# A change to a kernel

A Trainium2 kernel in Tile. Each change is traced through the code before it is run; then its result is given, and at the end why.

## The inputs

From the reference program:

~~~python
D_MODEL = 1024
BATCH = 1
SEQ = 512
DEPTH = 2
DEC_BATCH = 1
DEC_SEQ = 1024
PAST_LEN = 128
N_HEADS = 8
N_KV_HEADS = 2
HEAD_DIM = 64
ATT_WIDTH = N_HEADS * HEAD_DIM
KV_WIDTH = N_KV_HEADS * HEAD_DIM
WINDOW = 128
BLOCK = 128
ROPE_DIM = HEAD_DIM // 4
ROPE_THETA = 500000.0
F_GROUPS = 4
F_GROUP_DIM = 128
F_WIDTH = F_GROUPS * F_GROUP_DIM
PLE_DIM = 256
EPS = 1e-6
SPLITS = [ATT_WIDTH, KV_WIDTH, KV_WIDTH, ATT_WIDTH, F_WIDTH, F_WIDTH, D_MODEL, D_MODEL]
IN_WIDTH = sum(SPLITS)
SPLIT_IDX = list(np.cumsum(SPLITS)[:-1])
kernel_name = "hybrid_window_gqa_fnet_gated_encoder"
_drawn_inputs = setup_inputs
def setup_inputs(seed: int = 0) -> dict:
    key = jax.random.key(seed)
    ks = jax.random.split(key, 16)
    f32 = jnp.float32
    nrm = lambda k, shape, scale: jax.random.normal(k, shape, f32) * scale
    return {
        "x_prompt": nrm(ks[0], (BATCH, SEQ, D_MODEL), 1.0),
        "x_sample": nrm(ks[1], (DEC_BATCH, DEC_SEQ, D_MODEL), 1.0),
        "p_prompt": nrm(ks[2], (DEPTH, BATCH, SEQ, PLE_DIM), 1.0),
        "p_sample": nrm(ks[3], (DEPTH, DEC_BATCH, DEC_SEQ, PLE_DIM), 1.0),
        "ln1": 1.0 + nrm(ks[4], (DEPTH, D_MODEL), 0.01),
        "w_in": nrm(ks[5], (DEPTH, D_MODEL, IN_WIDTH), D_MODEL ** -0.5),
        "sink": nrm(ks[6], (DEPTH, N_HEADS), 0.5),
        "w_fmix": nrm(ks[7], (DEPTH, F_GROUPS, F_GROUP_DIM, F_GROUP_DIM), F_GROUP_DIM ** -0.5),
        "w_ao": nrm(ks[8], (DEPTH, ATT_WIDTH, D_MODEL), ATT_WIDTH ** -0.5),
        "w_fo": nrm(ks[9], (DEPTH, F_WIDTH, D_MODEL), F_WIDTH ** -0.5),
        "w_out": nrm(ks[10], (DEPTH, D_MODEL, D_MODEL), 0.5 * D_MODEL ** -0.5),
        "w_pe": nrm(ks[11], (DEPTH, PLE_DIM, D_MODEL), 0.5 * PLE_DIM ** -0.5),
        "ln_pg": 1.0 + nrm(ks[12], (DEPTH, D_MODEL), 0.01),
        "w_pg": nrm(ks[13], (DEPTH, D_MODEL, D_MODEL), D_MODEL ** -0.5),
        "ln_f": 1.0 + nrm(ks[14], (D_MODEL,), 0.01),
    }
def setup_inputs(seed=0):
    import zlib
    import numpy as np
    out = dict(_drawn_inputs(seed))
    spreads = {}
    factors = {'ln1': 8.0, 'sink': 8.0, 'ln_pg': 8.0, 'ln_f': 5.745}
    for name, (base, spread) in spreads.items():
        noise = np.random.default_rng([zlib.crc32(name.encode()), seed]).standard_normal(out[name].shape)
        drawn = base * np.exp(spread * noise) if base else spread * noise
        out[name] = __import__('jax').numpy.asarray(drawn.astype(out[name].dtype))
    for name, factor in factors.items():
        out[name] = (out[name] * factor).astype(out[name].dtype)
    return out
~~~

## The kernel

This version passes the check below. Parts that the changes do not touch are left out, as marked.

~~~python
import math
from contextlib import ExitStack
import numpy as np
import concourse.bass as bass
import concourse.tile as tile
from concourse import mybir
from concourse._compat import with_exitstack
F32 = mybir.dt.float32
F32R = mybir.dt.float32r
I32 = mybir.dt.int32
AF = mybir.ActivationFunctionType
ALU = mybir.AluOpType
PSUM = bass.MemoryType.PSUM
DRAM = bass.MemoryType.DRAM
P = 128
D = 1024
KD = D // P
DEPTH = 2
T = 512
SEQS = ((0, 512, (0,)), (1, 1024, (1, 2)))
CHUNK_SEQ = (0, 1, 1)
CHUNK_POS = (0, 0, 512)
NCH = 3
# ... lines 24 to 31 stand in the diff
    nc = tc.nc
    V, S, G, PE, SY = nc.vector, nc.scalar, nc.gpsimd, nc.tensor, nc.sync
    cpool = ctx.enter_context(tc.tile_pool(name="const", bufs=1))
    sb = ctx.enter_context(tc.tile_pool(name="sb", bufs=1))
    ps = ctx.enter_context(tc.tile_pool(name="ps", bufs=1, space=PSUM))
    dr = ctx.enter_context(tc.tile_pool(name="dr", bufs=1, space=DRAM))
    count, turn = [0], [0]
    def nm(s):
        count[0] += 1
        return f"{s}{count[0]}"
    def sbt(shape, dt, tag, bufs=None):
        return sb.tile(shape, dt, tag=tag, name=nm(tag), bufs=bufs or BUFS[tag])
    def scr():
        return sbt([P, T], F32, "scr")
    def big(shape, dt=F32):
        return sbt(shape, dt, "act")
    def pst(tag):
        return ps.tile([P, T], F32, tag=tag, name=nm(tag), bufs=2)
    def mm_ps():
        turn[0] += 1
        return pst(("mm", "sc", "o")[turn[0] % 3])
    def dram(shape, name):
        return dr.tile(shape, F32, tag=name, name=name)
    def f(t):
        return t.bitcast(F32)
    def hi_lo(hi, lo, src, lo_eng):
        S.copy(hi, src)
        lo_eng.tensor_tensor(lo, src, f(hi), op=ALU.subtract)
    def halves(src, lo_eng):
        t = big([P, 2, T], F32R)
        hi_lo(t[:, 0, :], t[:, 1, :], src, lo_eng)
        return t
    def mm3_steps(out, ws, xs, each):
        n = len(ws)
        for i, ((wh, wl), (xh, xl)) in enumerate(zip(ws, xs)):
            PE.matmul(out, wh, xh, start=i == 0, stop=False)
            PE.matmul(out, wh, xl, start=False, stop=False)
            PE.matmul(out, wl, xh, start=False, stop=i == n - 1)
            if (i + 1) % each == 0 and i + 1 < n:
                yield
    def mm3(out, ws, xs):
        for _ in mm3_steps(out, ws, xs, len(ws)):
            pass
    def const(src, shape, name):
        t = cpool.tile(shape, F32, tag=name, name=name)
        SY.dma_start(t, src)
        return t
    ln_sb = const(ln, [P, 5, KD], "ln_sb")
    mean_sb = cpool.tile([P, 1], F32, tag="mean_sb", name="mean_sb")
    V.memset(mean_sb, 1.0 / D)
    ident_sb = cpool.tile([P, P], F32, tag="ident_sb", name="ident_sb")
    mask_sb = cpool.tile([P, 3 * P], F32, tag="mask_sb", name="mask_sb")
    sink_sb = cpool.tile([P, DEPTH, 8], F32, tag="sink_sb", name="sink_sb")
    nsink_sb = cpool.tile([P, DEPTH, 8], F32, tag="nsink_sb", name="nsink_sb")
    dftc_sb = cpool.tile([P, 2, 2, P], F32R, tag="dftc_sb", name="dftc_sb")
    alt_sb = cpool.tile([P, 2], F32R, tag="alt_sb", name="alt_sb")
    def late_constants():
        SY.dma_start(mask_sb, mask)
        SY.dma_start(sink_sb, sink.partition_broadcast(P))
        V.tensor_scalar_mul(nsink_sb, sink_sb, -1.0)
        raw = big([P, 2, P])
        SY.dma_start(raw, dftc)
        hi_lo(dftc_sb[:, :, 0, :], dftc_sb[:, :, 1, :], raw, V)
        raw = big([P, 2])
        SY.dma_start(raw, alt)
        V.tensor_copy(alt_sb, raw)
    H = [dram([KD, P, T], f"h{c}") for c in range(NCH)]
    Q = [dram([P, 8, T], f"q{c}") for c in range(NCH)]
    K = [dram([P, 2, 2, s[1]], f"k{s[0]}") for s in SEQS]
    VV = [dram([s[1] // P, P, 2 * P], f"v{s[0]}") for s in SEQS]
    U = [dram([4, P, s[1]], f"u{s[0]}") for s in SEQS]
    GU = [dram([8, P, T], f"gu{c}") for c in range(NCH)]
# ... lines 104 to 119 stand in the diff
    def tick():
        due = [e for e in late if e[0] <= 1]
        late[:] = [e for e in late if e[0] > 1]
        for e in late:
# ... lines 124 to 135 stand in the diff
        def add(self, h, eng=G):
            if self.acc is None:
                self.acc = sbt([P, T], F32, "acc")
                S.activation(self.acc, h, AF.Square)
            else:
                sq = scr()
                S.activation(sq, h, AF.Square)
                eng.tensor_tensor(self.acc, self.acc, sq, op=ALU.add)
        def stats(self):
            st = pst("misc")
            for j in range(4):
                PE.matmul(st[:, j : j + 1], self.acc[:, j * P : (j + 1) * P], mean_sb, start=True, stop=True)
            v, r, z = (sbt([P, 4], F32, "tiny") for _ in range(3))
            V.tensor_scalar(v, st[:, 0:4], EPS, None, op0=ALU.add)
            V.tensor_scalar(r.bitcast(I32), v.bitcast(I32), 1, None, op0=ALU.arith_shift_right)
            V.tensor_scalar(r.bitcast(I32), r.bitcast(I32), -1.0, float(0x5F3759DF), op0=ALU.mult, op1=ALU.add)
            for _ in range(3):
                V.scalar_tensor_tensor(z, r, -0.5, r, op0=ALU.mult, op1=ALU.mult)
                V.tensor_tensor(z, z, v, op=ALU.mult)
                V.scalar_tensor_tensor(r, z, 1.5, r, op0=ALU.add, op1=ALU.mult)
            self.r = r
        def scale(self):
            rb_ps, r = pst("misc"), self.r
            for j in range(4):
                PE.transpose(rb_ps[:, j * P : (j + 1) * P], r[:, j : j + 1].to_broadcast([P, P]), ident_sb)
# ... lines 161 to 186 stand in the diff
                PE.transpose(tp[:, j * P : (j + 1) * P], a[:, j * P : (j + 1) * P], ident_sb)
            t = big([P, 4, 4, 64], F32R)
            tv = tp.rearrange("p (j h d) -> p j h d", j=4, h=2)
            S.copy(t[:, :, 0:4:3, :], tv)
# ... lines 191 to 358 stand in the diff
            SY.dma_start(raw, p[l, c].rearrange("k p t -> p k t"))
            return raw
        ws, raws = {}, []
        for k in range(2):
            raws.append(big([P, 2, T]))
            SY.dma_start(raws[-1], w_pe[l, k].rearrange("p (i d) -> p i d", i=2))
        raw = load(0)
        yield
        yield
        for k in range(2):
            for i in range(2):
                ws[k, i] = halves(raws[k][:, i, :], G)
        yield
        for c in range(NCH):
            ts = [halves(raw[:, k, :], V) for k in range(2)]
            parts = [(t[:, 0, :], t[:, 1, :]) for t in ts]
            yield
            for m in range(KD):
                if m == 4 and c + 1 < NCH:
                    raw = load(c + 1)
                o = slice(m % 4 * P, m % 4 * P + P)
                out = pst("sc")
                mm3(out, [(ws[k, m // 4][:, 0, o], ws[k, m // 4][:, 1, o]) for k in range(2)], parts)
                a = scr()
# ... lines 383 to 390 stand in the diff
            return qb, max(qb - 1, 0), min(qb + 2, n_blocks)
        def load(u):
            c, b, kv = units[u]
            s, (qb, k0, k1) = CHUNK_SEQ[c], window(c, b)
            if kv == 0:
                q = big([P, 8, P], F32R)
                SY.dma_start(f(q), Q[c][:, :, b * P : (b + 1) * P])
                blocks[c, b] = dict(q=q)
            kw = big([P, 2, (k1 - k0) * P], F32R)
            SY.dma_start(f(kw), K[s][:, kv, :, k0 * P : k1 * P])
            blocks[c, b][kv] = dict(kw=kw)
            if kv == 0:
                vw = big([P, k1 - k0, 2 * P], F32R)
                SY.dma_start(f(vw), VV[s][k0:k1].rearrange("j p d -> p j d"))
                blocks[c, b]["vw"] = vw
        def scores(u):
            c, b, kv = units[u]
# ... lines 408 to 410 left out
            q, kw = blocks[c, b]["q"], blocks[c, b][kv]["kw"]
            mx, nmx, rs, es, rd = (sbt([P, 4], F32, "stat") for _ in range(5))
            probs = []
            for i in range(4):
                head = 4 * kv + i
                sc = pst("sc")
                for j in range(2):
                    PE.matmul(sc[:, :W], q[:, head, :], kw[:, j, :], start=j == 0, stop=j == 1)
                if i % 2 == 0:
                    t = big([P, 2, W])
                pr, e = t[:, i % 2, :], slice(i, i + 1)
# ... lines 422 to 436 left out
        def values(u):
            c, b, kv = units[u]
            _, k0, k1 = window(c, b)
# ... lines 440 to 446 left out
            ts = []
# ... lines 448 to 481 left out
    def fourier(l, s):
        n_tok, chunks = SEQS[s][1], SEQS[s][2]
        half, quart = n_tok // 2, n_tok // 4
        n = n_tok // 512
        norm, tabs = 1.0 / math.sqrt(n_tok * P), (tab0, tab1)
        def load(g):
            u = big([P, n_tok])
            SY.dma_start(u, U[s][g])
            return u
        def fold(u):
# ... lines 492 to 496 left out
            us = []
# ... lines 498 to 508 left out
        raws = [big([P, 2, n, quart]) for _ in range(2)]
        for i, raw in enumerate(raws):
# ... lines 511 to 513 left out
        wt = halves(wraw, V)
# ... lines 515 to 523 left out
        for raw in raws:
# ... lines 525 to 529 left out
        for g in range(4):
            gs = slice(g * P, (g + 1) * P)
            us, um = folded
# ... lines 533 to 566 left out
            acc = [pst("sc"), pst("sc"), pst("o"), pst("o")]
            for i in range(4):
# ... lines 569 to 576 left out
                yield
            po_sb = big([P, 3, quart + 1])
            pe_sb, s1, s2 = (po_sb[:, i, :] for i in range(3))
            qo_sb = big([P, 3, quart])
            qe_sb, t1, t2 = (qo_sb[:, i, :] for i in range(3))
            S.activation(pe_sb[:, 0:quart:2], acc[0][:, 0:quart:2], AF.Identity, bias=am[:, 0:1])
            S.activation(pe_sb[:, quart:], acc[0][:, quart : quart + 1], AF.Identity, bias=am[:, 0:1], scale=norm)
            S.activation(pe_sb[:, 1::2], acc[0][:, 1:quart:2], AF.Identity, bias=am[:, 1:2])
            S.copy(qe_sb, acc[2][:, :quart])
            V.tensor_tensor(s1[:, :quart], pe_sb[:, :quart], acc[1][:, :quart], op=ALU.add)
            V.tensor_tensor(s2[:, :quart], pe_sb[:, :quart], acc[1][:, :quart], op=ALU.subtract)
            V.tensor_copy(s1[:, quart:], pe_sb[:, quart:])
            V.tensor_tensor(t1, qe_sb, acc[3][:, :quart], op=ALU.add)
            V.tensor_tensor(t2, qe_sb, acc[3][:, :quart], op=ALU.subtract)
            o = big([P, n_tok])
            V.tensor_copy(o[:, 0:1], s1[:, 0:1])
            V.tensor_tensor(o[:, 1 : quart + 1], s1[:, 1:], t1, op=ALU.subtract)
            G.tensor_tensor(o[:, 3 * quart :], s1[:, quart:0:-1], t1[:, ::-1], op=ALU.add)
            V.tensor_tensor(o[:, quart + 1 : half], s2[:, quart - 1 : 0 : -1], t2[:, quart - 2 :: -1], op=ALU.add)
            V.tensor_copy(o[:, half : half + 1], s2[:, 0:1])
            G.tensor_tensor(o[:, half + 1 : 3 * quart], s2[:, 1:quart], t2[:, : quart - 1], op=ALU.subtract)
            yield
            for i, c in enumerate(chunks):
                gu = gus[i]
                oc = o[:, i * T : (i + 1) * T]
                G.tensor_tensor(gu, gu, oc, op=ALU.mult)
                SY.dma_start(FX[c][:, 4 + g, :], gu)
            yield
    def chain(*gens):
        for g in gens:
# ... lines 607 to 653 stand in the diff
    ang = np.arange(1024, dtype=f32)[:, None] * inv[None, :]
    cos, sin = np.cos(ang.astype(np.float64)).T, np.sin(ang.astype(np.float64)).T
    rope = np.zeros((2, P, 1024), np.float64)
    rope[0] = 1.0
    for r in (0, 64):
        rope[0, r : r + 8], rope[0, r + 8 : r + 16] = cos, cos
        rope[1, r : r + 8], rope[1, r + 8 : r + 16] = -sin, sin
    i = np.arange(P)
    mask = np.zeros((P, 3, P), f32)
    mask[:, 0] = np.where(i[None, :] >= i[:, None], 0.0, -1e30)
    mask[:, 2] = np.where(i[None, :] <= i[:, None], 0.0, -1e30)
    def cs(a, n, scale):
# ... lines 666 to 669 left out
        return c * scale, s * scale
    dftc = np.stack(cs(np.outer(i, i), P, 1.0), 1).astype(f32)
    def table(n_tok):
        n, quart = n_tok // 512, n_tok // 4
        out = np.zeros((P, 4, n, quart), np.float64)
        scale = 1.0 / math.sqrt(n_tok * P)
        for par in range(2):
            for t in range(n):
                j = 2 * (t * P + i) + par
                out[:, par, t] = cs(np.outer(j, np.arange(quart)), n_tok, scale)[0]
                out[:, 2 + par, t] = cs(np.outer(j, np.arange(1, quart + 1)), n_tok, scale)[1]
        return out.astype(f32)
    alt = np.stack([np.where(i % 2 == 0, 1.0, -1.0), np.zeros(P)], 1)
    return dict(
        rope=rope.astype(f32), ident=np.eye(P, dtype=f32), mask=mask.reshape(P, 3 * P), dftc=dftc,
        tab0=table(512), tab1=table(1024), alt=alt.astype(f32),
    )
def _columns():
    heads = [h for i in range(4) for h in (i, 4 + i)]
    perm = np.concatenate([np.arange(h * 64, h * 64 + 64) for h in heads])
    q, k, v, ga, uf, gf, mga, mgf = (int(z) for z in np.cumsum([0, 512, 128, 128, 512, 512, 512, 1024]))
    r = np.arange
    cols = [k + r(128), v + r(128), q + perm, ga + perm, uf + r(512), gf + r(512)]
# ... lines 693 to 695 left out
def kernel(**inputs):
    import concourse.bacc as bacc
    from concourse.bass_utils import run_bass_kernel_spmd
    a = {k: np.asarray(v) for k, v in inputs.items()}
    cols, perm = _columns()
    def chunks(prompt, sample):
        t = np.concatenate([prompt, sample], axis=-2)
        t = t.reshape(*t.shape[:-2], NCH, T, t.shape[-1] // P, P)
        return np.ascontiguousarray(np.moveaxis(t, -3, -1))
    def tiles(w):
        d, k, m = w.shape
        return np.ascontiguousarray(w.reshape(d, k // P, P, m // P, P).transpose(0, 3, 2, 1, 4))
    arrays = dict(
        x=chunks(a["x_prompt"][0], a["x_sample"][0]),
        p=chunks(a["p_prompt"][:, 0], a["p_sample"][:, 0]),
        w_in=tiles(a["w_in"][:, :, cols]),
        w_af=tiles(np.concatenate([a["w_ao"][:, perm], a["w_fo"]], axis=1)),
        w_out=tiles(a["w_out"]), w_pe=a["w_pe"].reshape(DEPTH, 2, P, D), w_pg=tiles(a["w_pg"]),
        w_fm=np.ascontiguousarray(a["w_fmix"].transpose(0, 2, 1, 3)),
        ln=np.ascontiguousarray(np.stack([a["ln1"][0], a["ln1"][1], a["ln_pg"][0], a["ln_pg"][1], a["ln_f"]])
                                .reshape(5, KD, P).transpose(2, 0, 1)),
# ... lines 717 to 723 stand in the diff
    args["y"] = nc.dram_tensor("out_y", (NCH, KD, P, T), F32, kind="ExternalOutput").ap()
    with tile.TileContext(nc) as tc:
        trunk(tc, **args)
    r = run_bass_kernel_spmd(nc, [{f"in_{k}": v for k, v in arrays.items()}], core_ids=[0])
    out = np.asarray(r.results[0]["out_y"])
    out = np.ascontiguousarray(np.moveaxis(out, -1, 1)).reshape(NCH * T, D)
    return out[None, :T], out[None, T:]
~~~

## The check

Each version is built for the chip and then run in the instruction-level simulator with its race detector on. The run must end, and the outputs must be finite and agree with the reference within bounds. A version can fail by a data race, a semaphore race, a deadlock, NaN or inf, wrong values, a read of memory that it has not written, or a refusal by the build. The simulator fills memory that was never written with NaN and refuses most reads of bytes that still belong to an earlier tile. Tile gives a tile its slot at its first write; tiles of one tag take their slots in the order in which the code first writes them, while other ready work may be reordered; a deadlock over slots is found when the kernel is built.

## Change 1, to the kernel above

~~~diff
--- before.py
+++ after.py
@@ -24,8 +24,8 @@
 EPS = 1e-6
 MT_K, MT_V, MT_Q, MT_GA, MT_U, MT_GF, MT_G = 0, 1, 2, 6, 10, 14, 18
 NMT = 34
-RATE, FOURIER, RATE_F = 1.2, 165, 1.1
-BUFS = dict(act=36, scr=9, raw=2, wsp=2, acc=3, rb=3, tiny=12, stat=20)
+PAIR = (1, 2)
+BUFS = dict(act=32, scr=9, raw=4, wt=4, wsp=9, acc=3, rb=3, tiny=12, stat=20)
 @with_exitstack
 def trunk(ctx: ExitStack, tc: tile.TileContext, x, p, w_in, w_af, w_out, w_pe, w_pg, w_fm,
           ln, sink, rope, ident, mask, dftc, tab0, tab1, alt, y):
@@ -104,16 +104,84 @@
     GT = [dram([2 * KD, P, T], f"gt{c}") for c in range(NCH)]
     FX = [dram([P, 8, T], f"fx{c}") for c in range(NCH)]
     PL = [dram([KD, P, T], f"pl{c}") for c in range(NCH)]
-    def load_w(src, pieces=((KD, G),)):
-        raw = sbt([P, KD, P], F32, "raw")
-        t = sbt([P, 2, KD, P], F32R, "wsp")
-        k = 0
-        for n, eng in pieces:
-            r = slice(k, k + n)
-            SY.dma_start(raw[:, r], src[:, r])
-            hi_lo(t[:, 0, r], t[:, 1, r], raw[:, r], eng)
-            k += n
-        return [(t[:, 0, i, :], t[:, 1, i, :]) for i in range(KD)]
+    def load_w(src, eng=G, ks=(0, 4)):
+        n = 4 * len(ks)
+        raw = sbt([P, n, P], F32, "raw")
+        SY.dma_start(raw, src[:, ks[0] : ks[0] + n])
+        out = []
+        for k in range(0, n, 4):
+            t = sbt([P, 2, 4, P], F32R, "wsp")
+            hi_lo(t[:, 0], t[:, 1], raw[:, k : k + 4], eng)
+            out += [(t[:, 0, i, :], t[:, 1, i, :]) for i in range(4)]
+        return out
+    class Pair:
+        ORDER = ("A11", "S2", "S1", "S3", "A12", "A22", "S4")
+        def __init__(self, src0, src1):
+            r0, r1 = (sbt([P, KD, P], F32, "raw") for _ in range(2))
+            SY.dma_start(r0, src0)
+            SY.dma_start(r1, src1)
+            self.a = dict(A11=r0[:, :4], A12=r0[:, 4:], A21=r1[:, :4], A22=r1[:, 4:])
+            self.w = {}
+        def prepare(self, i):
+            a, name = self.a, self.ORDER[i]
+            if i == 1:
+                for s in ("S1", "S2", "S3", "S4"):
+                    a[s] = sbt([P, 4, P], F32, "wt")
+                G.tensor_tensor(a["S1"], a["A21"], a["A22"], op=ALU.add)
+                G.tensor_tensor(a["S2"], a["S1"], a["A11"], op=ALU.subtract)
+                G.tensor_tensor(a["S3"], a["A11"], a["A21"], op=ALU.subtract)
+                G.tensor_tensor(a["S4"], a["A12"], a["S2"], op=ALU.subtract)
+            t = sbt([P, 2, 4, P], F32R, "wsp")
+            hi_lo(t[:, 0], t[:, 1], a[name], V if i % 2 else G)
+            self.w[name] = [(t[:, 0, k, :], t[:, 1, k, :]) for k in range(4)]
+        def all(self):
+            for i in range(7):
+                self.prepare(i)
+            return self
+        def steps(self, x, finish, following):
+            a, b, c = pst("mm"), pst("sc"), pst("o")
+            def product(bank, name, xs, first):
+                for k, ((wh, wl), (xh, xl)) in enumerate(zip(self.w[name], xs)):
+                    for n, (w, v) in enumerate(((wh, xh), (wh, xl), (wl, xh))):
+                        PE.matmul(bank, w, v, start=first and k == 0 and n == 0, stop=k == 3 and n == 2,
+                                  skip_group_check=True)
+            def prepare(i):
+                if following is not None:
+                    following.prepare(i)
+            product(a, "A11", x["B11"], True)
+            s1 = scr()
+            S.copy(s1, a)
+            prepare(0)
+            yield
+            product(b, "S2", x["T2"], True)
+            q = scr()
+            V.tensor_tensor(q, b, s1, op=ALU.add)
+            prepare(1)
+            yield
+            product(c, "S1", x["T1"], True)
+            prepare(2)
+            yield
+            product(b, "S3", x["T3"], False)
+            v = scr()
+            V.tensor_tensor(v, b, s1, op=ALU.add)
+            prepare(3)
+            yield
+            product(a, "A12", x["B21"], False)
+            finish(0, 0, a, False)
+            V.tensor_tensor(v, c, v, op=ALU.add)
+            finish(1, 1, v, True)
+            prepare(4)
+            yield
+            product(b, "A22", x["T4"], False)
+            V.tensor_tensor(s1, b, s1, op=ALU.add)
+            finish(1, 0, s1, True)
+            prepare(5)
+            yield
+            product(c, "S4", x["B22"], False)
+            V.tensor_tensor(q, c, q, op=ALU.add)
+            finish(0, 1, q, True)
+            prepare(6)
+            yield
     late = []
     def after(n, fn):
         late.append([n, fn])
@@ -124,12 +192,6 @@
             e[0] -= 1
         for _, fn in due:
             fn()
-    def split(h, gain, k):
-        t = big([P, 2, T], F32R)
-        g = ln_sb[:, gain, k : k + 1]
-        S.activation(t[:, 0, :], h, AF.Copy, scale=g)
-        V.scalar_tensor_tensor(t[:, 1, :], h, g, f(t[:, 0, :]), op0=ALU.mult, op1=ALU.subtract)
-        return t[:, 0, :], t[:, 1, :]
     class Norm:
         def __init__(self):
             self.acc = None
@@ -161,26 +223,60 @@
             rb = sbt([P, T], F32, "rb")
             V.tensor_copy(rb, rb_ps)
             return rb
-    def project(l, parts, norms, w):
-        rope_sb, rbs = [], []
-        def rope_tables():
-            raws = []
-            for pos in (0, T):
-                raws.append(big([P, 2, T]))
-                SY.dma_start(raws[-1], rope[:, :, pos : pos + T].rearrange("i p t -> p i t"))
-            return raws
-        def roped(out, c):
+    def normed(u, i, k, gain, rb):
+        V.scalar_tensor_tensor(u[:, i, :], u[:, i, :], ln_sb[:, gain, k : k + 1], rb, op0=ALU.mult, op1=ALU.mult)
+    def two(t):
+        return t[:, 0, :], t[:, 1, :]
+    def prompt_parts(us, gain, rb):
+        for k in range(KD):
+            normed(us[k // 2], k % 2, k, gain, rb)
+        return [two(halves(us[k // 2][:, k % 2, :], V)) for k in range(KD)]
+    def pair_parts(x, u1, u2):
+        t = big([P, 2, T])
+        x["B11"].append(two(halves(u1[:, 0, :], V)))
+        G.tensor_tensor(t[:, 0, :], u1[:, 1, :], u1[:, 0, :], op=ALU.subtract)
+        G.tensor_tensor(t[:, 1, :], u2[:, 1, :], t[:, 0, :], op=ALU.subtract)
+        x["T2"].append(two(halves(t[:, 1, :], V)))
+        x["T1"].append(two(halves(t[:, 0, :], V)))
+        G.tensor_tensor(u1[:, 0, :], u2[:, 1, :], u1[:, 1, :], op=ALU.subtract)
+        x["T3"].append(two(halves(u1[:, 0, :], V)))
+        x["B21"].append(two(halves(u2[:, 0, :], V)))
+        G.tensor_tensor(u2[:, 0, :], u2[:, 0, :], t[:, 1, :], op=ALU.subtract)
+        x["T4"].append(two(halves(u2[:, 0, :], V)))
+        x["B22"].append(two(halves(u2[:, 1, :], V)))
+    def empty_pair():
+        return {n: [] for n in ("B11", "T2", "T1", "T3", "B21", "T4", "B22")}
+    def reload(k):
+        us = []
+        for kk in (k, k + 4):
+            u = big([P, 2, T])
+            for i, c in enumerate(PAIR):
+                SY.dma_start(u[:, i, :], H[c][kk])
+            us.append(u)
+        return us
+    def pair_normed(x, gain, rbs, source):
+        for k in range(4):
+            us = source(k)
+            for j in range(2):
+                for i in range(2):
+                    normed(us[j], i, k + 4 * j, gain, rbs[i])
+            yield
+            pair_parts(x, *us)
+            yield
+    class Projection:
+        def __init__(self, l, chunks):
+            self.l, self.rope = l, {}
+            for c in chunks:
+                self.rope[c] = big([P, 2, T])
+                SY.dma_start(self.rope[c], rope[:, :, CHUNK_POS[c] : CHUNK_POS[c] + T].rearrange("i p t -> p i t"))
+        def roped(self, out, c):
             a, b = scr(), scr()
-            V.tensor_tensor(a, out, rope_sb[c][:, 0, :], op=ALU.mult)
+            V.tensor_tensor(a, out, self.rope[c][:, 0, :], op=ALU.mult)
             V.stream_shuffle(b, out, [i + 8 if i < 8 else i - 8 if i < 16 else i for i in range(32)])
-            G.tensor_tensor(b, b, rope_sb[c][:, 1, :], op=ALU.mult)
+            G.tensor_tensor(b, b, self.rope[c][:, 1, :], op=ALU.mult)
             V.tensor_tensor(a, a, b, op=ALU.add)
             return halves(a, V)
-        def scaled(out, c):
-            a = scr()
-            V.tensor_tensor(a, out, rbs[c], op=ALU.mult)
-            return a
-        def transposed(a, c):
+        def transposed(self, a, c):
             s, pos = CHUNK_SEQ[c], CHUNK_POS[c]
             tp = pst("misc")
             for j in range(4):
@@ -191,168 +287,249 @@
             V.tensor_tensor(t[:, :, 1:3, :], tv, f(t[:, :, 0:4:3, :]), op=ALU.subtract)
             SY.dma_start(VV[s][pos // P : pos // P + 4].rearrange("j p d -> p j d"),
                          f(t).rearrange("p j h d -> p j (h d)"))
-        def scale(c):
-            rbs.append(norms[c].scale())
-            t = big([P, 2, T])
-            for i in range(2):
-                V.tensor_tensor(t[:, i, :], raws[CHUNK_POS[c] // T][:, i, :], rbs[c], op=ALU.mult)
-            rope_sb.append(t)
-        def finish(m, c, out):
+        def finish(self, m, c, out, in_sbuf):
             s, pos = CHUNK_SEQ[c], CHUNK_POS[c]
-            if m == 0:
-                scale(c)
+            def copied():
+                if in_sbuf:
+                    return out
+                a = scr()
+                S.copy(a, out)
+                return a
             if m == MT_K:
-                t = roped(out, c)
+                t = self.roped(out, c)
                 for r in (0, 64):
                     for kv in range(2):
                         SY.dma_start(K[s][r : r + 64, kv, :, pos : pos + T], f(t)[64 * kv : 64 * kv + 64])
             elif m == MT_V:
-                a = scaled(out, c)
-                after(1, lambda: transposed(a, c))
+                a = copied()
+                after(1, lambda: self.transposed(a, c))
             elif m < MT_GA:
-                t = roped(out, c)
+                t = self.roped(out, c)
                 to = Q[c].rearrange("(a d) h t -> d a h t", a=2)
                 for kv in range(2):
                     SY.dma_start(to[:, :, 4 * kv + m - MT_Q, :], f(t)[64 * kv : 64 * kv + 64])
             elif MT_U <= m < MT_GF:
-                SY.dma_start(U[s][m - MT_U, :, pos : pos + T], scaled(out, c))
+                SY.dma_start(U[s][m - MT_U, :, pos : pos + T], copied())
             elif m < MT_G:
-                a, b = scaled(out, c), scr()
-                S.activation(b, a, AF.Tanh, scale=0.5)
-                V.scalar_tensor_tensor(b, b, 1.0, a, op0=ALU.add, op1=ALU.mult)
+                b = scr()
+                S.activation(b, out, AF.Tanh, scale=0.5)
+                V.scalar_tensor_tensor(b, b, 1.0, out, op0=ALU.add, op1=ALU.mult)
                 SY.dma_start(GU[c][m - MT_GA if m < MT_U else 4 + m - MT_GF], b)
             else:
-                a = scaled(out, c)
-                S.activation(a, a, AF.Tanh, scale=0.5)
+                a = out if in_sbuf else scr()
+                S.activation(a, out, AF.Tanh, scale=0.5)
                 SY.dma_start(GT[c][m - MT_G], a)
-        raws = rope_tables()
+    def project_prompt(l, parts, w, following):
+        p = Projection(l, (0,))
         for m in range(NMT):
-            following = load_w(w_in[l, m + 1]) if m + 1 < NMT else load_w(w_af[l, 0])
-            for c in range(NCH):
-                first = NCH * m + c
-                out = mm_ps() if first < 6 else pst("mm")
-                yield from mm3_steps(out, w, parts[c], 2)
+            w_next = load_w(w_in[l, m + 1]) if m + 1 < NMT else following()
+            out = mm_ps() if m < 7 else pst("mm")
+            yield from mm3_steps(out, w, parts, 2)
+            tick()
+            p.finish(m, 0, out, False)
+            yield
+            w = w_next
+        handed.append(w)
+    def project_pair(l, x, w, following):
+        p = Projection(l, PAIR)
+        for m in range(0, NMT, 2):
+            w_next = Pair(w_in[l, m + 2], w_in[l, m + 3]) if m + 2 < NMT else None
+            for _ in w.steps(x, lambda i, j, out, sb: p.finish(m + i, PAIR[j], out, sb), w_next):
                 tick()
-                if m == 0:
-                    norms[c].stats()
-                    after(2, lambda c=c, out=out: finish(0, c, out))
+                yield
+            w = w_next
+        handed.append(following())
+    def gate_out(out, in_sbuf, pl, h):
+        a = out if in_sbuf else scr()
+        S.activation(a, out, AF.Tanh, scale=0.5)
+        V.scalar_tensor_tensor(a, a, 1.0, pl, op0=ALU.add, op1=ALU.mult)
+        V.scalar_tensor_tensor(h, a, 0.5, h, op0=ALU.mult, op1=ALU.add)
+    def result(c, hs, r):
+        for m in range(KD):
+            o, h, g = scr(), hs[m], ln_sb[:, 4, m : m + 1]
+            if m % 3 == 2:
+                S.activation(h, h, AF.Copy, scale=g)
+                G.tensor_tensor(o, h, r, op=ALU.mult)
+            else:
+                V.scalar_tensor_tensor(o, h, g, r, op0=ALU.mult, op1=ALU.mult)
+            SY.dma_start(y[c, m], o)
+    def merge_prompt(l, w, following):
+        last = l == DEPTH - 1
+        xs = early.pop(0)
+        merged, hs, norm = [], [], Norm()
+        for m in range(KD):
+            w_next = load_w(w_af[l, m + 1] if m + 1 < KD else w_out[l, 0])
+            ga, gf = scr(), scr()
+            SY.dma_start(ga, GT[0][2 * m])
+            SY.dma_start(gf, GT[0][2 * m + 1])
+            ao = pst("mm")
+            yield from mm3_steps(ao, w[:4], xs[:4], 2)
+            yield
+            V.scalar_tensor_tensor(ga, ga, 1.0, ao, op0=ALU.add, op1=ALU.mult)
+            fo = pst("mm")
+            yield from mm3_steps(fo, w[4:], xs[4:], 2)
+            yield
+            V.scalar_tensor_tensor(gf, gf, 1.0, fo, op0=ALU.add, op1=ALU.mult)
+            if m % 2 == 0:
+                merged.append(big([P, 2, T]))
+            G.tensor_tensor(merged[-1][:, m % 2, :], ga, gf, op=ALU.add)
+            w = w_next
+        xs = [two(halves(merged[k // 2][:, k % 2, :], V)) for k in range(KD)]
+        for m in range(KD):
+            w_next = load_w(w_out[l, m + 1] if m + 1 < KD else w_pg[l, 0])
+            out = pst("mm")
+            yield from mm3_steps(out, w, xs, 2)
+            yield
+            old = scr()
+            SY.dma_start(old, x[0, m] if l == 0 else H[0][m])
+            if m % 2 == 0:
+                hs.append(big([P, 2, T]))
+            h = hs[-1][:, m % 2, :]
+            V.scalar_tensor_tensor(h, out, 0.25, old, op0=ALU.mult, op1=ALU.add)
+            norm.add(h)
+            w = w_next
+        norm.stats()
+        yield
+        yield
+        rb = norm.scale()
+        yield
+        xs = []
+        for k in range(KD):
+            u = scr()
+            V.scalar_tensor_tensor(u, hs[k // 2][:, k % 2, :], ln_sb[:, 2 + l, k : k + 1], rb, op0=ALU.mult, op1=ALU.mult)
+            xs.append(two(halves(u, V)))
+            yield
+        norm = Norm()
+        for m in range(KD):
+            w_next = load_w(w_pg[l, m + 1]) if m + 1 < KD else following()
+            out = pst("mm")
+            yield from mm3_steps(out, w, xs, 2)
+            yield
+            pl, h = scr(), hs[m // 2][:, m % 2, :]
+            SY.dma_start(pl, PL[0][m])
+            gate_out(out, False, pl, h)
+            norm.add(h)
+            if not last:
+                SY.dma_start(H[0][m], h)
+            w = w_next
+        handed.append(w)
+        norm.stats()
+        yield
+        yield
+        rb = norm.scale()
+        if last:
+            result(0, [hs[m // 2][:, m % 2, :] for m in range(KD)], rb)
+        norms[0] = rb
+    def merge_pair(l, w, following):
+        last = l == DEPTH - 1
+        xa, xf = early.pop(0)
+        part, x = {}, empty_pair()
+        tiles = [(j, j + 4) for j in range(4)]
+        jobs = [(h, j, i) for h in range(2) for j in range(4) for i in range(2)]
+        def load(n):
+            h, j, i = jobs[n]
+            return load_w(w_af[l, j + 4 * i], V if n % 2 else G, (4 * h,))
+        for n, (h, j, i) in enumerate(jobs):
+            m = j + 4 * i
+            w_next = load(n + 1) if n + 1 < len(jobs) else Pair(w_out[l, 0], w_out[l, 4])
+            if h == 0:
+                part[m] = big([P, 2, T])
+            if h == 1 and n == len(jobs) - 2:
+                pass
+            for ci, c in enumerate(PAIR):
+                g = scr()
+                SY.dma_start(g, GT[c][2 * m + h])
+                out = mm_ps()
+                mm3(out, w, (xa, xf)[h][ci])
+                to = part[m][:, ci, :]
+                if h == 0:
+                    V.scalar_tensor_tensor(to, g, 1.0, out, op0=ALU.add, op1=ALU.mult)
                 else:
-                    finish(m, c, out)
+                    V.scalar_tensor_tensor(g, g, 1.0, out, op0=ALU.add, op1=ALU.mult)
+                    G.tensor_tensor(to, to, g, op=ALU.add)
                 yield
-            w = following
-        handed.append(w)
-    def merge(l, w):
-        last = l == DEPTH - 1
-        raws, first = early.pop(), early.pop()
-        parts = [first]
-        merged = [[] for _ in range(NCH)]
-        for m in range(KD):
-            following = load_w(w_af[l, m + 1] if m + 1 < KD else w_out[l, 0])
-            for c in range(NCH):
-                ga, gf = scr(), scr()
-                if m == 0 and c + 1 < NCH:
-                    parts.append(split_mixed(raws))
-                    if c == 0:
-                        raws = load_mixed(2)
-                SY.dma_start(ga, GT[c][2 * m])
-                SY.dma_start(gf, GT[c][2 * m + 1])
-                ao, fo = mm_ps(), mm_ps()
-                mm3(ao, w[:4], parts[c][:4])
-                mm3(fo, w[4:], parts[c][4:])
-                V.scalar_tensor_tensor(ga, ga, 1.0, ao, op0=ALU.add, op1=ALU.mult)
-                V.scalar_tensor_tensor(gf, gf, 1.0, fo, op0=ALU.add, op1=ALU.mult)
-                if m % 2 == 0:
-                    merged[c].append(big([P, 2, T]))
-                G.tensor_tensor(merged[c][-1][:, m % 2, :], ga, gf, op=ALU.add)
-            w = following
-        parts = []
-        for c in range(NCH):
-            ts = [halves(merged[c][k // 2][:, k % 2, :], V) for k in range(KD)]
-            parts.append([(t[:, 0, :], t[:, 1, :]) for t in ts])
-        hs, norm, rb = [[] for _ in range(NCH)], [Norm() for _ in range(NCH)], [None] * NCH
-        for m in range(KD):
-            following = load_w(w_out[l, m + 1] if m + 1 < KD else w_pg[l, 0])
-            for c in range(NCH):
-                out = mm_ps()
-                mm3(out, w, parts[c])
+            if n + 1 == len(jobs):
+                w_next.all()
+            if h == 1 and i == 1:
+                pair_parts(x, part[j], part[j + 4])
+            w = w_next
+        norm = [Norm(), Norm()]
+        def out_finish(j):
+            def finish(i, ci, out, in_sbuf):
+                m, c = j + 4 * i, PAIR[ci]
                 old = scr()
-                SY.dma_start(old, x[c, m] if l == 0 else H[c][m])
-                if m % 2 == 0:
-                    hs[c].append(big([P, 2, T]))
-                h = hs[c][-1][:, m % 2, :]
-                V.scalar_tensor_tensor(h, out, 0.25, old, op0=ALU.mult, op1=ALU.add)
-                norm[c].add(h)
-            w = following
-        parts = [None] * NCH
-        for c in range(NCH):
-            parts[c] = [split(hs[c][k // 2][:, k % 2, :], 2 + l, k) for k in range(KD)]
-        norm2, norm = norm, [Norm() for _ in range(NCH)]
-        def finish(m, c, out):
-            if m == 0:
-                rb[c] = norm2[c].scale()
-            pl, a = scr(), scr()
-            SY.dma_start(pl, PL[c][m])
-            V.tensor_tensor(a, out, rb[c], op=ALU.mult)
-            S.activation(a, a, AF.Tanh, scale=0.5)
-            V.scalar_tensor_tensor(a, a, 1.0, pl, op0=ALU.add, op1=ALU.mult)
-            h = hs[c][m // 2][:, m % 2, :]
-            V.scalar_tensor_tensor(h, a, 0.5, h, op0=ALU.mult, op1=ALU.add)
-            norm[c].add(h, V if last and c == NCH - 1 and m > 3 else G)
-            if not last:
-                SY.dma_start(H[c][m], h)
-        def result(c):
-            r = norm[c].scale()
-            for m in range(KD):
-                o, h, g = scr(), hs[c][m // 2][:, m % 2, :], ln_sb[:, 4, m : m + 1]
-                if m % 3 == 2:
-                    S.activation(h, h, AF.Copy, scale=g)
-                    G.tensor_tensor(o, h, r, op=ALU.mult)
+                SY.dma_start(old, x_in[c, m] if l == 0 else H[c][m])
+                V.scalar_tensor_tensor(old, out, 0.25, old, op0=ALU.mult, op1=ALU.add)
+                SY.dma_start(H[c][m], old)
+                norm[ci].add(old)
+            return finish
+        for j in range(4):
+            w_next = Pair(w_out[l, j + 1], w_out[l, j + 5]) if j < 3 else Pair(w_pg[l, 0], w_pg[l, 4])
+            yield from w.steps(x, out_finish(j), w_next)
+            w = w_next
+        rbs = []
+        for n in norm:
+            n.stats()
+        for n in norm:
+            rbs.append(n.scale())
+        x = empty_pair()
+        yield from pair_normed(x, 2 + l, rbs, reload)
+        norm = [Norm(), Norm()]
+        hs = {}
+        def pg_finish(j):
+            def finish(i, ci, out, in_sbuf):
+                m, c = j + 4 * i, PAIR[ci]
+                pl = scr()
+                SY.dma_start(pl, PL[c][m])
+                if last:
+                    if (ci, m) not in hs:
+                        t = big([P, 2, T])
+                        hs[ci, j], hs[ci, j + 4] = t[:, 0, :], t[:, 1, :]
+                    h = hs[ci, m]
                 else:
-                    V.scalar_tensor_tensor(o, h, g, r, op0=ALU.mult, op1=ALU.mult)
-                SY.dma_start(y[c, m], o)
-        groups = ((0, 1), (2,)) if last else (range(NCH),)
-        for n, group in enumerate(groups):
-            for m in range(KD):
-                if m + 1 < KD or n + 1 < len(groups):
-                    alone = last and (m == KD - 1 or n == 1)
-                    following = load_w(w_pg[l, (m + 1) % KD], ((4, G), (4, V)) if alone else ((KD, G),))
-                elif not last:
-                    following = load_w(w_in[l + 1, 0])
-                for c in group:
-                    out = mm_ps()
-                    mm3(out, w, parts[c])
-                    tick()
-                    if m == 0:
-                        norm2[c].stats()
-                        after(min(2, len(group)), lambda c=c, out=out: finish(0, c, out))
-                    else:
-                        finish(m, c, out)
-                w = following
-            if not last:
-                for c in group:
-                    parts[c] = [split(hs[c][k // 2][:, k % 2, :], l + 1, k) for k in range(KD)]
-            elif n == 0:
-                for c in group:
-                    norm[c].stats()
-                    result(c)
-            else:
-                norm[NCH - 1].stats()
-                result(NCH - 1)
-        return parts, norm, w
+                    h = scr()
+                SY.dma_start(h, H[c][m])
+                gate_out(out, in_sbuf, pl, h)
+                norm[ci].add(h)
+                if not last:
+                    SY.dma_start(H[c][m], h)
+            return finish
+        for j in range(4):
+            w_next = Pair(w_pg[l, j + 1], w_pg[l, j + 5]) if j < 3 else None
+            yield from w.steps(x, pg_finish(j), w_next)
+            w = w_next
+        if following is not None:
+            handed.append(following())
+        for n in norm:
+            n.stats()
+        for n, c in zip(norm, PAIR):
+            rb = n.scale()
+            norms[c] = rb
+            if last:
+                result(c, [hs[c - 1, m] for m in range(KD)], rb)
     def load_mixed(c):
         ts = [big([P, 2, T]) for _ in range(4)]
         for k, t in enumerate(ts):
             SY.dma_start(t, FX[c][:, 2 * k : 2 * k + 2, :])
         return ts
-    def split_mixed(raws):
+    def start_merge_prompt():
+        raws = load_mixed(0)
+        yield
         ts = [halves(raws[k // 2][:, k % 2, :], V) for k in range(8)]
-        return [(t[:, 0, :], t[:, 1, :]) for t in ts]
-    def start_merge():
-        raws = load_mixed(0)
-        for _ in range(4):
-            yield
-        early.append(split_mixed(raws))
-        early.append(load_mixed(1))
+        early.append([two(t) for t in ts])
+    def start_merge_pair():
+        out = []
+        for h in range(2):
+            out.append([])
+            for c in PAIR:
+                ps_ = []
+                for k in range(2):
+                    t = big([P, 2, T])
+                    SY.dma_start(t, FX[c][:, 4 * h + 2 * k : 4 * h + 2 * k + 2, :])
+                    ps_ += [two(halves(t[:, i, :], V)) for i in range(2)]
+                    yield
+                out[-1].append(ps_)
+        early.append(out)
     def embed(l):
         def load(c):
             raw = big([P, 2, T])
@@ -383,8 +560,8 @@
                 S.copy(a, out)
                 SY.dma_start(PL[c][m], a)
                 yield
-    def attention(l):
-        units = [(c, b, kv) for c in range(NCH) for b in range(4) for kv in range(2)]
+    def attention(l, chunks):
+        units = [(c, b, kv) for c in chunks for b in range(4) for kv in range(2)]
         blocks = {}
         def window(c, b):
             qb, n_blocks = CHUNK_POS[c] // P + b, SEQS[CHUNK_SEQ[c]][1] // P
@@ -607,47 +784,76 @@
             yield from g
     def run(main, others):
         n, due = 0, 0.0
-        aux, after, rate = others.pop(0)
+        aux, start, rate = others.pop(0) if others else (iter(()), 0, 0.0)
         for _ in main:
             n += 1
             if others and n == others[0][1]:
                 for _ in aux:
                     pass
-                aux, after, rate = others.pop(0)
-            if n >= after:
+                aux, start, rate = others.pop(0)
+            if n >= start:
                 due += rate
                 while due >= 1.0:
                     due -= 1.0
                     next(aux, None)
         for _ in aux:
             pass
-    early, handed = [], []
-    w = load_w(w_in[0, 0], ((2, V), (2, G), (4, G)))
-    xs, parts, norms = [], [], []
-    for c in range(NCH):
-        xs.append([])
+    x_in = x
+    early, handed, norms = [], [], {}
+    def first_parts():
+        us, n = [], Norm()
         for k in range(0, KD, 2):
-            xs[c].append(big([P, 2, T]))
-            if k + c == 0:
-                for i in range(2):
-                    SY.dma_start(xs[c][-1][:, i, :], x[c, i])
-            else:
-                SY.dma_start(xs[c][-1], x[c, k : k + 2].rearrange("k p t -> p k t"))
-        parts.append([split(xs[c][k // 2][:, k % 2, :], 0, k) for k in range(KD)])
-    SY.dma_start(ident_sb, ident)
-    for c in range(NCH):
-        n = Norm()
+            us.append(big([P, 2, T]))
+            for i in range(2):
+                SY.dma_start(us[-1][:, i, :], x[0, k + i])
+        SY.dma_start(ident_sb, ident)
         for k in range(KD):
-            n.add(xs[c][k // 2][:, k % 2, :], V if c == 0 else G)
-        norms.append(n)
+            n.add(us[k // 2][:, k % 2, :], V)
+        n.stats()
+        return prompt_parts(us, 0, n.scale())
+    def next_parts():
+        us = []
+        for k in range(0, KD, 2):
+            us.append(big([P, 2, T]))
+            for i in range(2):
+                SY.dma_start(us[-1][:, i, :], H[0][k + i])
+        return prompt_parts(us, 1, norms[0])
+    def first_pair(into):
+        us, ns = [], [Norm(), Norm()]
+        for k in range(4):
+            us.append([])
+            for kk in (k, k + 4):
+                u = big([P, 2, T])
+                for i, c in enumerate(PAIR):
+                    SY.dma_start(u[:, i, :], x[c, kk])
+                    ns[i].add(u[:, i, :])
+                us[-1].append(u)
+                yield
+        for n in ns:
+            n.stats()
+        yield
+        rbs = [n.scale() for n in ns]
+        yield
+        yield from pair_normed(into, 0, rbs, lambda k: us[k])
+    w = load_w(w_in[0, 0])
+    parts = first_parts()
     late_constants()
     for l in range(DEPTH):
-        run(project(l, parts, norms, w), [
-            (embed(l), 4 * NCH * MT_GA, 1.2),
-            (attention(l), 4 * NCH * MT_U, RATE),
-            (chain(fourier(l, 0), fourier(l, 1), start_merge()), 4 * NCH * MT_U + FOURIER, RATE_F),
+        xs = empty_pair()
+        pair = first_pair(xs) if l == 0 else pair_normed(xs, 1, [norms[c] for c in PAIR], reload)
+        run(project_prompt(l, parts, w, lambda: Pair(w_in[l, 0], w_in[l, 1]).all()), [
+            (embed(l), 2, 1.0),
+            (attention(l, (0,)), 4 * MT_GA + 8, 1.2),
+            (chain(fourier(l, 0), start_merge_prompt(), pair), 4 * MT_GA + 80, 2.5),
         ])
-        parts, norms, w = merge(l, handed.pop())
+        run(project_pair(l, xs, handed.pop(), lambda: load_w(w_af[l, 0])), [])
+        run(merge_prompt(l, handed.pop(), lambda: load_w(w_af[l, 0], G, (0,))), [
+            (chain(attention(l, PAIR), fourier(l, 1), start_merge_pair()), 0, 2.2),
+        ])
+        run(merge_pair(l, handed.pop(), (lambda: load_w(w_in[l + 1, 0])) if l + 1 < DEPTH else None), [])
+        if l + 1 < DEPTH:
+            w = handed.pop()
+            parts = next_parts()
 def _constants():
     f32 = np.float32
     inv = (f32(500000.0) ** (-np.arange(0, 16, 2, dtype=f32) / f32(16))).astype(f32)
@@ -717,7 +923,7 @@
         sink=a["sink"],
         **_constants(),
     )
-    nc = bacc.Bacc("TRN2", target_bir_lowering=False, num_devices=1)
+    nc = bacc.Bacc("TRN2", target_bir_lowering=False, num_devices=1, dynamic_dma_scratch_size=256)
     args = {}
     for name, v in arrays.items():
         args[name] = nc.dram_tensor(f"in_{name}", v.shape, mybir.dt.from_np(v.dtype), kind="ExternalInput").ap()
~~~

### Trace

1. Hunks, in order.
   - BUFS: act 36→32, raw 2→4, new tag wt of 4, wsp 2→9 (shape now [P,2,4,P]). RATE constants go, PAIR arrives.
   - load_w is cut into groups of four k. New class Pair holds seven weight combinations and uses PSUM tags mm, sc and o.
   - split is removed. New normed, two, prompt_parts, pair_parts, reload and pair_normed all work on tiles of tag act.
   - project becomes Projection, project_prompt and project_pair. merge becomes merge_prompt and merge_pair. start_merge is split in two.
   - attention gains a chunks argument.
   - The driver loop is reordered around `run`.
   - Bacc gets `dynamic_dma_scratch_size=256`.

2. Space is added in bytes per partition, with padding to 32 B.
   - act 32·4096 = 131072; scr 9·2048 = 18432; raw 4·4096 = 16384; wt 4·2048 = 8192; wsp 9·4096 = 36864.
   - acc 6144; rb 6144; tiny 12·32 = 384; stat 20·32 = 640.
   - Constants: ln 160, mean 32, ident 512, mask 1536, sink 64, nsink 64, dftc 2048, alt 32, which makes 4448.
   - The sum is 228704. The Trainium skill's SBUF page gives 224 KiB active, 229376 B, less the descriptor scratch. With the scratch at 256 B that leaves about 229000 B, so a few hundred bytes remain.
   - It fits if the argument shrinks that reserve, and every DMA printed is issued by SY, so no software descriptors need it.

3. Is the seven-product algebra right?
   - With B11=u1[0], B12=u1[1], B21=u2[0] and B22=u2[1], the code forms T1=B12−B11, T2=B22−T1, T3=B22−B12 and T4=B21−T2.
   - Bank a holds P(A11·B11), copied to s1. q = S2T2+s1. Bank b then adds S3T3, and v = b+s1.
   - a adds A12·B21, which is C11. v = c+v with c=S1T1, which is C22. b adds A22·T4, and b+s1 is C21 (T4 has its sign reversed, so plus is right). c adds S4·B22, and c+q is C12.
   - The finish indices (0,0), (1,1), (1,0), (0,1) match these. The algebra closes.

4. PSUM: is continuing after a read legal? `start=first and k == 0 and n == 0` starts each bank once, and later products pass first=False. The PSUM page allows a synchronised read of a partial sum, and the bits stay set until the next first_mm in that bank. Each bank belongs to one tile, so the continuation adds. Each Vector read there has one PSUM operand, as in `V.tensor_tensor(q, b, s1` and `V.tensor_tensor(v, c, v`, and GpSimd gets only SBUF tiles.

5. Weight slots at the handover: the last project_prompt weight holds 2 wsp tiles, and `Pair(...).all()` needs 7, so 9 in all. During steps, `prepare(0)` of the following pair comes after A11's product, and each later prepare follows one more product. Nine suffice as long as the products themselves can run. raw: two pairs of two tiles, four slots. That closes too, conditionally on the operands.

6. Operands of the pair, tag act. Each `halves` call does `t = big([P, 2, T], F32R)`, one slot of 32. pair_parts calls it seven times per k, and pair_normed loops `for k in range(4)`. That makes 28 tiles. They stay live throughout project_pair, whose every `product` reads all four k of its list for all 17 pairs. Alone, 28 plus two rope tiles leaves two for `roped` and `transposed`. Is anything else of tag act alive across that phase?

7. The third aux entry of project_prompt is `chain(fourier(l, 0), start_merge_prompt(), pair)`. start_merge_prompt runs `ts = [halves(raws[k // 2][:, k % 2, :], V) for k in range(8)]` and appends them to `early`. These are eight act tiles, first written before any tile of `pair`, because the chain places them earlier. Their readers are in merge_prompt: `xs = early.pop(0)`, then `xs[:4]` and `xs[4:]` for every m up to 7. The driver calls merge_prompt after `project_pair(...)` has finished. So eight slots are held from before the pair is built until after it is consumed.

8. The count by hand for l=0, assuming everything else has drained: project_prompt's 8 parts and its rope tile, and all attention and fourier tiles.
   - early 8. first_pair's us: 4·2 = 8. Total 16.
   - k=0: t and seven halves give 24. Then t, u1 and u2 go, leaving 8+6+7 = 21.
   - k=1: 21+8 = 29, falling to 8+4+14 = 26.
   - k=2: eight more would be 34. B11, T2, T1, T3, B21 and others fill the pool at 32. u1 is free once T3 is split and t once T4 is formed, so this trip may squeeze through; it leaves 8+2+21 = 31.
   - k=3: B11's halves take the 32nd slot. t then needs a 33rd. The live tiles are 8 early, 22 halves, u1 and u2. u1 and u2 still have readers that come after t, beginning with `G.tensor_tensor(t[:, 0, :], u1[:, 1, :], u1[:, 0, :]`.
   
   Even with all temporaries gone, 8+28 = 36 exceeds 32.

9. Can reordering free a slot? There are two ways out.
   - The 22 halves are read by project_pair's products. Each needs the k=3 entries only at its end, but the 28 tiles also serve the remaining 16 pairs, so none is released by starting early.
   - The early eight are read by merge_prompt's matmuls, which need `load_w(w_af[l, 0])` in wsp. Tiles of wsp are first written in code order, and all of project_pair's come first. A11 of the first pair is not released until its k=3 matmul, which reads `x["B11"][3]`; S2 of that pair needs `x["T2"][3]`, which is never written. The nine wsp slots fill with seven of the first pair and two of the next, and the later ones wait.
   
   So act waits for merge_prompt, merge_prompt waits for wsp, wsp waits for the pair's products, and these wait for act. The cycle is closed.

10. Does layer order or a left-out line change this? The unseen attention and fourier lines can only add act tiles. `early` is popped nowhere but in the two merges. `run` exhausts every aux, by `for _ in aux: pass`, so the eight tiles and the pair are always both emitted before project_pair.

11. Remaining places, briefly.
    - `hs[c - 1, m]` matches keys ci 0 and 1.
    - `load_w(..., (4 * h,))` gives n = 4 and four pairs, as `mm3` takes with four xs.
    - `norms[c]` is set for all chunks in layer 0 before use in layer 1.
    - `x_in` is bound before the closures run.
    - H[c] is written by out_finish before `reload`.

12. Weighing. Space is tight but sums below the limit, and the algebra and PSUM use hold. The act pool must carry 36 persistent tiles in 32 slots across project_pair on every schedule. The scheduler meets that cycle while building, before any simulated value exists. The forecast is a deadlock over slots.

Verdict before the run: it deadlocks (chance of passing: 4 in 100).

### Result

The version deadlocked.

~~~text
DeadlockException: Deadlock detected!
Tile raw698_3419 (needed by I-3421, InstDMACopy from kernel.py::121) is waiting for a slot of tag 'raw' of pool 'sb' (bufs=4); all of that tag's slots are held by raw638_3073, raw639_3074, raw667_3246, raw668_3247.
Tile act627_3022 (needed by I-3026, InstTensorTensor from kernel.py::237) is waiting for a slot of tag 'act' of pool 'sb' (bufs=32); all of that tag's slots are held by act539_2689, act540_2692, act541_2695, act542_2698, act543_2701, act544_2704, act545_2707, act546_2710, act566_2780, act573_2804, act589_2878, act590_2883, act591_2886, act592_2890, act593_2893, act594_2897, act595_2900, act597_2914, act598_2919, act599_2922, act600_2926, act601_2929, act602_2933, act603_2936, act606_2953, act607_2958, act608_2961, act609_2965, act610_2968, act611_2972, act612_2975, act628_3023.
Tile wsp657_3180 (needed by I-3181, InstTensorCopy from kernel.py::58) is waiting for a slot of tag 'wsp' of pool 'sb' (bufs=9); all of that tag's slots are held by wsp620_2997, wsp621_3000, wsp622_3003, wsp623_3006, wsp624_3009, wsp625_3012, wsp650_3119, wsp651_3134, wsp653_3151.
Tile wt678_3287 (needed by I-3291, InstTensorTensor from kernel.py::133) is waiting for a slot of tag 'wt' of pool 'sb' (bufs=4); all of that tag's slots are held by wt649_3114, wt675_3284, wt676_3285, wt677_3286.
If the tiles on a line above must be live at the same time, raise bufs= for their tag or give some of them another tag.
  line 931, in kernel: with tile.TileContext(nc) as tc:
~~~

## Trying a fix

Steps 6 to 8 found it: act539 to act546 are the early eight, act566 and act573 are u1 and u2, and 22 halves fill 32, so t (act627) waits. The prompt operands must be made after project_pair; last-layer `hs` repeats the slip, 28 plus 8.

~~~diff
--- before.py
+++ after.py
@@ -482,16 +482,9 @@
                 pl = scr()
                 SY.dma_start(pl, PL[c][m])
-                if last:
-                    if (ci, m) not in hs:
-                        t = big([P, 2, T])
-                        hs[ci, j], hs[ci, j + 4] = t[:, 0, :], t[:, 1, :]
-                    h = hs[ci, m]
-                else:
-                    h = scr()
+                h = scr()
                 SY.dma_start(h, H[c][m])
                 gate_out(out, in_sbuf, pl, h)
                 norm[ci].add(h)
-                if not last:
-                    SY.dma_start(H[c][m], h)
+                SY.dma_start(H[c][m], h)
             return finish
         for j in range(4):
@@ -503,4 +496,9 @@
         for n in norm:
             n.stats()
+        if last:
+            for k in range(4):
+                for i, u in enumerate(reload(k)):
+                    for ci in range(2):
+                        hs[ci, k + 4 * i] = u[:, ci, :]
         for n, c in zip(norm, PAIR):
             rb = n.scale()
@@ -845,7 +843,8 @@
             (embed(l), 2, 1.0),
             (attention(l, (0,)), 4 * MT_GA + 8, 1.2),
-            (chain(fourier(l, 0), start_merge_prompt(), pair), 4 * MT_GA + 80, 2.5),
+            (chain(fourier(l, 0), pair), 4 * MT_GA + 80, 2.5),
         ])
         run(project_pair(l, xs, handed.pop(), lambda: load_w(w_af[l, 0])), [])
+        run(start_merge_prompt(), [])
         run(merge_prompt(l, handed.pop(), lambda: load_w(w_af[l, 0], G, (0,))), [
             (chain(attention(l, PAIR), fourier(l, 1), start_merge_pair()), 0, 2.2),
~~~

With the early eight gone, building the last k peaks at 29 act tiles, once the prompt's parts drain, and project_pair holds 28 plus two rope tiles, leaving two. The last gate keeps h in scr and reloads it from H after the 28 are done. No buffer total changes. Left-out attention and fourier lines could still overfill act during merge_prompt, and merge_pair reaches exactly 32, so a hidden second deadlock or wrong value remains possible. Chance of passing: 66 in 100.

The patched version passed the check.

The run shows that neither feared second fault occurs; it counts no tiles, and it was no run on a chip. The 29 holds if each temporary's slot is free once its last reader is done; if u1 and t are held to the end of the last k, the sum is 31, which still fits in 32. The patch cures the fault. It gives up preparing the prompt's operands beside project_prompt. "must be made after project_pair" is too strong: late in project_pair, finished products free tiles. That `hs` "repeats the slip" is unproven: the last A11 product can free four B11 tiles.

## Why change 1 failed

The rule is in the text of the check: a tile takes its slot at its first write, and tiles of one tag are first written in code order. A set that is read only after a phase, but written before that phase's own operands, therefore keeps its slots through the whole phase, unless its readers can be reordered ahead.

Before the change the sum just fitted. The 24 tiles of `parts` were written before start_merge's eight `halves` and four raw tiles, which made 36 in a pool of `act=36`.

On a chip. The build stops while the instructions are being ordered, so no program exists and nothing reaches a chip.

The trace in hindsight. The forecast was right. Steps 7 and 8 decided it.

Step 9 is false in one count, "seven of the first pair and two of the next". The message shows six and three. B11 for k=3 had been written, as step 8 itself says, so the first pair's A11 tile could be released. The cycle stands all the same.

The result settles step 8's assumption that attention and fourier tiles had drained; it and step 10 leaned on lines left out. The patched version passed, so the space, algebra and PSUM use that steps 2 to 4 accepted hold in the check.

To carry over. When a change makes an operand set stay live through a whole phase, add to it every tile of the same tag written earlier but read only after that phase. Compare the sum with `bufs`, including the temporaries at the last trip.
